# A change to a kernel

A Trainium2 kernel in Tile. Each change is traced through the code before it is run; then its result is given, and at the end why.

## The inputs

From the reference program:

~~~python
D_MODEL = 1024
BATCH = 1
SEQ = 256
DEPTH = 1
DEC_BATCH = 1
DEC_SEQ = 1024
PAST_LEN = 128
N_HEADS = 8
QK_NOPE_DIM = 64
QK_ROPE_DIM = 64
V_HEAD_DIM = 64
Q_LORA_RANK = 384
KV_LORA_RANK = 256
ATTN_WIDTH = N_HEADS * V_HEAD_DIM
ROPE_BASE = 10000.0
Q_BLOCK = 128
CONV_WIDTH = 512
CONV_KERNEL = 31
D_FF = 4 * D_MODEL
NORM_EPS = 1e-6
N_MOD = 6
COL_SPLITS = (
    2 * CONV_WIDTH,
    2 * CONV_WIDTH + Q_LORA_RANK,
    2 * CONV_WIDTH + Q_LORA_RANK + KV_LORA_RANK,
    2 * CONV_WIDTH + Q_LORA_RANK + KV_LORA_RANK + QK_ROPE_DIM,
    2 * CONV_WIDTH + Q_LORA_RANK + KV_LORA_RANK + QK_ROPE_DIM + D_MODEL,
)
IN_COLS = 2 * CONV_WIDTH + Q_LORA_RANK + KV_LORA_RANK + QK_ROPE_DIM + 2 * D_MODEL
kernel_name = "hybrid_conformer_mla_encoder"
_first_inputs = setup_inputs
_narrow_inputs = setup_inputs
~~~

The reference program's inputs, by name, type and shape:

~~~text
x_prompt: float32 [1, 256, 1024]
x_sample: float32 [1, 1024, 1024]
c_prompt: float32 [1, 1024]
c_sample: float32 [1, 1024]
ada_w: float32 [1, 1024, 6144]
ada_b: float32 [1, 6144]
norm_mix_g: float32 [1, 1024]
w_in: float32 [1, 1024, 3776]
q_norm_g: float32 [1, 384]
w_q_up: float32 [1, 384, 1024]
kv_norm_g: float32 [1, 256]
w_kv_up: float32 [1, 256, 1024]
w_attn_o: float32 [1, 512, 1024]
conv_dw: float32 [1, 31, 512]
conv_dw_b: float32 [1, 512]
conv_ln_g: float32 [1, 512]
conv_ln_b: float32 [1, 512]
w_conv_out: float32 [1, 512, 1024]
w_out: float32 [1, 1024, 1024]
norm_mlp_g: float32 [1, 1024]
w_mlp_up: float32 [1, 1024, 4096]
w_mlp_down: float32 [1, 4096, 1024]
final_g: float32 [1024]
~~~

## The kernel

This version passes the check below. Parts that the changes do not touch are left out, as marked.

~~~python
import numpy as np
import concourse.bass as bass
import concourse.tile as tile
from concourse import mybir
from concourse.masks import make_identity
F32 = mybir.dt.float32
F32R = mybir.dt.float32r
AF = mybir.ActivationFunctionType
ALU = mybir.AluOpType
AX = mybir.AxisListType
D = 1024
TS, TP = 1024, 256
T = TS + TP
NT = T // 128
KD = D // 128
FF = 4096
NF = FF // 128
H = 8
QL, KVL, RD = 384, 256, 64
CW, CK, PAD = 512, 31, 15
UW = T + 4 * PAD
ZW = UW - 2 * PAD
EPS = 1e-6
# ... lines 24 to 26 left out
class Stream:
    def __init__(self, raw_bufs):
# ... lines 29 to 32 left out
        self.raws = {}
        self.out = {}
    def add(self, load, split):
        self.req.append((load, split))
        return len(self.req) - 1
    def _dma(self, upto):
        while self.ndma < min(upto, len(self.req)):
            self.raws[self.ndma] = self.req[self.ndma][0]()
            self.ndma += 1
    def _split(self, i):
        self._dma(i + 1)
        self.out[i] = self.req[i][1](self.raws.pop(i))
# ... lines 45 to 47 left out
    def ahead(self, i):
        while self.nsplit <= min(i, len(self.req) - 1):
            self._split(self.nsplit)
        self.prefetch()
    def get(self, i, look=1):
        self.ahead(i)
        self.ahead(i + look)
        return self.out.pop(i)
def encoder_kernel(tc, x_prompt, x_sample, c_prompt, c_sample, ada_w, ada_b, norm_mix_g, w_in,
                   q_norm_g, w_q_up, kv_norm_g, w_kv_up, w_attn_o, conv_dw, conv_dw_b, conv_ln_g,
                   conv_ln_b, w_conv_out, w_out, norm_mlp_g, w_mlp_up, w_mlp_down, final_g,
# ... lines 59 to 62 left out
    def y_rows(t):
        return y_sample[0, t * 128:(t + 1) * 128, :] if t < 8 else y_prompt[0, (t - 8) * 128:(t - 7) * 128, :]
    def chunk_of(t):
        return (t // 4, (t % 4) * 128) if t < 8 else (2, (t - 8) * 128)
    def pool(name, bufs=1, side=None, space=None):
        kw = {}
        if side:
            kw["side"] = side
        if space:
            kw["space"] = space
        if space != bass.MemoryType.DRAM:
            kw["reuse_waits"] = "tile"
        cm = tc.tile_pool(name=name, bufs=bufs, **kw)
        return cm, cm.__enter__()
    def close(cm):
        cm.__exit__(None, None, None)
    dr_cm, dr = pool("dr", space=bass.MemoryType.DRAM)
    co_cm, co = pool("co", side="left")
    wp_cm, wp = pool("wp", side="left")
    ps_cm, ps = pool("ps1", space=bass.MemoryType.PSUM)
    al_cm, al = pool("al", side="right")
    al.tile([128, 56], F32, name="al_pad")
    def bank(tag, name, bufs, shape=(128, 512)):
        return ps.tile(list(shape), F32, tag=tag, name=name, bufs=bufs)
    sig_c = dr.tile([KD, 128, T], F32, name="sig_c")
    sig_a = dr.tile([KD, 128, T], F32, name="sig_a")
    m1_d = dr.tile([KD, 128, T], F32, name="m1_d")
    kr_d = dr.tile([2, 64, T], F32, name="kr_d")
    k_d = dr.tile([4, 2, 128, T], F32, name="k_d")
    o_d = dr.tile([4, 128, T], F32, name="o_d")
# ... lines 93 to 99 stand in the diff
    nc.sync.dma_start(crow[0:8], c_sample.rearrange("o (k p) -> (o k) p", p=128))
    nc.sync.dma_start(crow[8:16], c_prompt.rearrange("o (k p) -> (o k) p", p=128))
    wada = ada_w[0].rearrange("(k p) n -> k p n", p=128)
    ada_raw = {}
    def ada_load(k):
        raw = sp.tile([128, 2048], F32, tag="ar", name="ar", bufs=4)
        nc.sync.dma_start(raw, wada[k][:, 0:2048])
        ada_raw[k] = raw
    ada_load(0)
    ident = co.tile([128, 128], F32, name="ident")
    make_identity(nc, ident)
    neghalf = co.tile([128, 4], F32, name="neghalf")
    nc.gpsimd.memset(neghalf, -0.5)
# ... lines 113 to 120 left out
    for nm, v, n in (("nm", norm_mix_g, 8), ("nl", norm_mlp_g, 8), ("db", conv_dw_b, 4), ("lg", conv_ln_g, 4),
                     ("lb", conv_ln_b, 4), ("qg", q_norm_g, 3), ("kg", kv_norm_g, 2), ("ab", ada_b, 48)):
        vsrc.append((r0, n, v.rearrange("o (k p) -> (o k) p", p=128)))
        VO[nm] = r0
        r0 += n
    def hi_lo(h, l, raw, eng_h="a", eng_l="g"):
        if eng_h == "a":
            nc.scalar.activation(h, raw, AF.Copy)
        else:
            nc.vector.tensor_copy(h, raw)
        e = nc.gpsimd if eng_l == "g" else nc.vector
        e.tensor_tensor(l, raw, h.bitcast(F32), op=ALU.subtract)
    WS = Stream(2)
    def w_load(src, shape):
        def load():
            raw = wp.tile(shape, F32, tag="wr", name="wr", bufs=2)
            nc.sync.dma_start(raw, src)
            return raw
        return load
    def w_add(src, shape, eng_l="g"):
        def split(raw):
            h = wp.tile(shape, F32R, tag="wh", name="wh", bufs=2)
            l = wp.tile(shape, F32R, tag="wl", name="wl", bufs=2)
            hi_lo(h, l, raw, "a", eng_l)
            return h, l
        return WS.add(w_load(src, shape), split)
    def rstd_of(out, ss, inv_n):
        nc.gpsimd.tensor_scalar(out, ss, inv_n, EPS, op0=ALU.mult, op1=ALU.add)
        nc.gpsimd.tensor_tensor(out, out, neghalf[:, 0:out.shape[1]], op=ALU.pow)
# ... lines 150 to 152 left out
    cps = bank("t", "cps", 4, (128, 16))
# ... lines 154 to 157 left out
    vt = co.tile([128, 81], F32, name="vt")
    def v_turn():
        vps = bank("t", "vps", 4, (128, 81))
        nc.tensor.transpose(vps, vrow, ident[:81, :81])
        nc.vector.tensor_copy(vt, vps)
    def vcol(nm, k):
        return vt[:, VO[nm] + k:VO[nm] + k + 1]
    mods = [co.tile([128, 8, 2], F32, name=f"mod{m}") for m in range(6)]
    def mod_finish(m, rows_ps, mp):
        rows = mp.tile([128, 512], F32, tag="rows", name="rows", bufs=1)
        nc.scalar.activation(rows, rows_ps, AF.Copy)
        def turn():
            mps = bank("t", "mps", 4)
# ... lines 171 to 173 left out
            for i in range(2):
# ... lines 175 to 177 left out
                nc.vector.tensor_tensor(dst, pv[:, i, :, :, 0:2], bias, op=ALU.add)
# ... lines 179 to 181 left out
    def gate_rows(m, i, mp):
        gps = bank("t", "gps", 4, (16, 128))
# ... lines 184 to 187 left out
    def gate_bc(t, i, g):
        src = g_d[i].rearrange("(k g) d -> g k d", g=2)[g]
        nc.sync.dma_start(t.rearrange("p (k d) -> p k d", d=128), src.partition_broadcast(128))
    def scale_gain(m, nm, out):
        g = vt[:, VO[nm]:VO[nm] + 8].unsqueeze(2).to_broadcast([128, 8, 2])
        nc.vector.scalar_tensor_tensor(out=out, in0=mods[m], scalar=1.0, in1=g, op0=ALU.add, op1=ALU.mult)
    h_cm, hp = pool("h1", side="right")
    Hh = [hp.tile([128, KD, n], F32R, name=f"Hh{c}") for c, (_, n) in enumerate(CH)]
    Hl = [hp.tile([128, KD, n], F32R, name=f"Hl{c}") for c, (_, n) in enumerate(CH)]
    xp_cm, xp = pool("xp", side="right")
    xts = {}
    xrs = {}
    def x_load(t):
        xt = xp.tile([128, D], F32, tag="xt", name="xt", bufs=8)
        nc.sync.dma_start(xt, x_rows(t))
        xts[t] = xt
    def x_norm(t):
        xt = xts[t]
        junk = xp.tile([128, D], F32, tag="junk", name="junk", bufs=1)
        ss = co.tile([128, 1], F32, tag="ss", name="ss", bufs=8)
        nc.scalar.activation(junk, xt, AF.Square, accum_out=ss)
        rs = co.tile([128, 1], F32, tag="rs", name="rs", bufs=8)
        rstd_of(rs, ss, 1.0 / D)
        xrs[t] = rs
    def x_scale(t):
        nc.vector.tensor_scalar(xts[t], xts[t], xrs[t], None, op0=ALU.mult)
    def modulate(dst_h, dst_l, pst, a, b, fp, n, eng_l):
        hf = fp.tile([128, 512 if fp is xp else n], F32, tag="hf", name="hf", bufs=2)
        nc.scalar.activation(hf[:, :n], pst, AF.Identity, bias=b, scale=a)
        hi_lo(dst_h, dst_l, hf[:, :n], "v", eng_l)
# ... lines 218 to 222 left out
    for half in (1, 0):
        COLS += [GC0 + half * D + m * 128 for m in range(KD)]
# ... lines 225 to 227 left out
    aps = bank("t", "aps", 4)
    for k in range(8):
        raw = ada_raw.pop(k)
        for n in range(4):
            ada_products(aps, k, n, raw[:, n * 512:(n + 1) * 512])
        if k + 4 < 8:
            ada_load(k + 4)
        if k == 3:
            for r0, n, src in vsrc:
                nc.sync.dma_start(vrow[r0:r0 + n], src)
# ... lines 238 to 242 left out
    A1 = co.tile([128, 8, 2], F32, name="A1")
# ... lines 244 to 248 left out
    scale_gain(1, "nm", A1)
# ... lines 250 to 261 left out
    def h_turn(c, k):
        t0, n = CH[c]
        g = GROUP[c]
        pst = bank("t", "xt_ps", 4)
# ... lines 266 to 269 left out
    def passes(o, wh, wl, xh, xl, first, last):
        nc.tensor.matmul(o, lhsT=wh, rhs=xh, start=first, stop=False)
# ... lines 272 to 280 left out
    def fmajor(w, Xh, Xl, nk, between=None):
        wh, wl = w
# ... lines 283 to 313 left out
    for c in range(2):
        for k in range(KD):
            for i in range(2):
                wh, wl = w_first[i]
# ... lines 318 to 321 left out
    for k in range(KD):
        wh, wl = w_first[0]
# ... lines 324 to 342 left out
        def f():
            if t == 0:
                nc.vector.tensor_scalar(z[j], u[j][:, 0:ZW], dwt[:, j, 0:1], vcol("db", j), op0=ALU.mult, op1=ALU.add)
            else:
                nc.vector.scalar_tensor_tensor(out=z[j], in0=u[j][:, t:t + ZW], scalar=dwt[:, j, t:t + 1], in1=z[j],
                                               op0=ALU.mult, op1=ALU.add)
            return 1.45
        return f
    AS = Stream(6)
    for m in (2, 4):
        for i in range(16):
            src = wada[i // 2][:, m * D + (i % 2) * D:m * D + (i % 2) * D + D]
            def load(src=src):
                raw = ad.tile([128, D], F32, tag="ar", name="adr", bufs=6)
# ... lines 357 to 383 left out
    def between(c, half):
        tick(TB if c < 2 else TB / 2)
    for j in range(4):
# ... lines 387 to 390 left out
        else:
# ... lines 392 to 394 left out
            wh, wl = w_first[1]
# ... lines 396 to 402 left out
    def ln_stats(t):
# ... lines 404 to 406 left out
        def f():
            zps = bank("t", "zps", 4)
            for j in range(4):
                nc.tensor.transpose(zps[:, j * 128:(j + 1) * 128], z[j][:, zc:zc + 128], ident)
            st = co.tile([128, 6], F32, tag="st", name="st", bufs=4)
            mv = co.tile([128, 2], F32, tag="mv", name="mv", bufs=4)
            nc.vector.bn_stats(st, zps)
            nc.vector.bn_aggr(mv, st)
            rs = co.tile([128, 1], F32, tag="rs", name="rs", bufs=8)
            rstd_of(rs, mv[:, 1:2], 1.0)
            keep.update(zps=zps, mv=mv, rs=rs)
            return 1.2
# ... lines 419 to 427 left out
        def f():
            pst = bank("t", "zt_ps", 4)
            for i in range(n // 128):
                nc.tensor.transpose(pst[:, i * 128:(i + 1) * 128], ln[t0 // 128 + i][:, j * 128:(j + 1) * 128], ident)
            sg = zsp.tile([128, 512], F32, tag="zsg", name="zsg", bufs=2)
            nc.scalar.activation(sg[:, :n], pst[:, :n], AF.Sigmoid, scale=vcol("lg", j), bias=vcol("lb", j))
            yv = zsp.tile([128, 512], F32, tag="zy", name="zy", bufs=2)
            nc.vector.tensor_scalar(yv[:, :n], pst[:, :n], vcol("lg", j), vcol("lb", j), op0=ALU.mult, op1=ALU.add)
            nc.gpsimd.tensor_tensor(yv[:, :n], yv[:, :n], sg[:, :n], op=ALU.mult)
            keep["yv"] = yv
            return 1.2
# ... lines 439 to 489 left out
    NKV = KVL + RD
# ... lines 491 to 496 left out
    def kv_split(k):
        wh = kvw.tile([128, NKV], F32R, name=f"kvh{k}")
        wl = kvw.tile([128, NKV], F32R, name=f"kvl{k}")
# ... lines 500 to 524 left out
    def q_split(raw):
        wh = qsp.tile([128, 3, 128], F32R, tag="wqh", name="wqh", bufs=2)
        wl = qsp.tile([128, 3, 128], F32R, tag="wql", name="wql", bufs=2)
# ... lines 528 to 533 left out
    for h in range(H):
        def load(h=h):
            raw = qsp.tile([128, 3, 128], F32, tag="wqr", name="wqr", bufs=2)
# ... lines 537 to 554 left out
    def q_wsplit(k):
        wh, wl = q_h[:, k, :], q_l[:, k, :]
# ... lines 557 to 559 left out
    def qa_products(part, t):
# ... lines 561 to 563 left out
        for k in range(KD):
            xh, xl = Hh[c][:, k, o:o + 128], Hl[c][:, k, o:o + 128]
            wh, wl = whl[k]
# ... lines 567 to 570 left out
        ss = co.tile([128, 1], F32, tag="ss", name="ss", bufs=8)
        nc.scalar.activation(qs[:, :nrm], pq[:, :nrm], AF.Square, accum_out=ss)
        rs = co.tile([128, 1], F32, tag="rs", name="rs", bufs=8)
# ... lines 574 to 604 left out
    for part in (1, 0):
        for t in range(NT):
# ... lines 607 to 612 left out
            if part == 0 and t == 0:
# ... lines 614 to 617 left out
                def wk_load(k):
                    raw = wk.tile([128, 1024], F32, tag="wkr", name="wkr", bufs=1)
# ... lines 620 to 627 left out
            if part == 0 and t in (2, 5):
                k = t // 3
                wh = wk.tile([128, 2, H, 64], F32R, name=f"wkh{k}")
                wl = wk.tile([128, 2, H, 64], F32R, name=f"wkl{k}")
# ... lines 632 to 640 left out
    at_cm, at = pool("at", side="right")
# ... lines 642 to 686 left out
    def emit_q2(n):
# ... lines 688 to 691 left out
        tg = "" if w == 512 else "p"
# ... lines 693 to 696 left out
        sums = co.tile([128, 4], F32, tag="sums", name="sums", bufs=3)
# ... lines 698 to 705 left out
    def emit_s2(n):
# ... lines 707 to 710 left out
        kk = slice(TS, T)
# ... lines 712 to 716 left out
        nm = co.tile([128, 2], F32, tag="nm2", name="nm2", bufs=2)
        nc.vector.tensor_reduce(nm, S.rearrange("p (i k) -> p i k", i=2), axis=AX.X, op=ALU.max, negate=True)
        for i in range(2):
            def exp(i=i):
                P = a2.tile([128, TP], F32, tag="Pp", name="Pp", bufs=2)
                st_[n]["P"].append(P)
                nc.scalar.activation(P, S[:, i * TP:(i + 1) * TP], AF.Exp, bias=nm[:, i:i + 1], scale=1.0,
                                     accum_out=st_[n]["sums"][:, i:i + 1])
            late.append([exp, 0])
    def emit_s(n, i):
# ... lines 727 to 731 left out
        for b in range(0, kn, 512):
            e = min(512, kn - b)
            kk = slice(k0 + b, k0 + b + e)
# ... lines 735 to 737 left out
        nm = co.tile([128, 1], F32, tag="nm", name="nm", bufs=8)
        nc.vector.reduce_max(nm, S[:, :kn], axis=AX.X, negate=True)
        def exp():
            P = a2.tile([128, TS], F32, tag="P", name="P", bufs=8)
            st_[n]["P"].append(P)
            nc.scalar.activation(P[:, :kn], S[:, :kn], AF.Exp, bias=nm, scale=1.0,
                                 accum_out=st_[n]["sums"][:, i:i + 1])
# ... lines 745 to 783 left out
    def emit_r(n):
# ... lines 785 to 793 left out
        src = r_d[h, t0 // 128:t0 // 128 + nq, :].rearrange("t p -> (t p)")
# ... lines 795 to 809 left out
    for j in range(4):
# ... lines 811 to 813 left out
        for c, (t0, n) in enumerate(CH):
            for k in range(2):
                wh = kvw2[k][0][:, 0, 2 * j:2 * j + 2, :].rearrange("p h d -> p (h d)")
                wl = kvw2[k][1][:, 0, 2 * j:2 * j + 2, :].rearrange("p h d -> p (h d)")
                passes(outs[c], wh, wl, kn_h[:, k, t0:t0 + n], kn_l[:, k, t0:t0 + n], k == 0, k == 1)
        if j == 0:
            qa_turn(*prev)
            for i in range(2):
                src = slice(64 * i, 64 * i + 64)
# ... lines 823 to 837 left out
    for t in range(NT):
        tok = slice(t * 128, (t + 1) * 128)
        pv = bank("t", "vps2", 4)
        for k in range(2):
            wh = kvw2[k][0][:, 1].rearrange("p h d -> p (h d)")
            wl = kvw2[k][1][:, 1].rearrange("p h d -> p (h d)")
# ... lines 844 to 865 left out
    ev = {}
# ... lines 867 to 901 left out
    def wo_req(k):
        def split(raw):
            p_ = wo_pool[k // 4]
            wh = p_.tile([128, 1024], F32R, name=f"woh{k}")
            wl = p_.tile([128, 1024], F32R, name=f"wol{k}")
# ... lines 907 to 937 left out
    def open_o0():
        nonlocal wp, o1
        wp, o1 = late_pools["wp"][1], late_pools["o1"][1]
# ... lines 941 to 957 left out
        for f, args in ev.get(g, []):
# ... lines 959 to 973 left out
    mc_cm, mcp = pool("mc", side="right")
# ... lines 975 to 978 left out
    o2_cm, o2 = pool("o2", side="right")
# ... lines 980 to 986 left out
    gl = {}
    def gates_load(i):
# ... lines 989 to 996 left out
        gl[i] = (ga, m1)
# ... lines 998 to 1002 left out
    for i, (m, c) in enumerate(MC):
# ... lines 1004 to 1006 left out
        wh, wl = wm[m]
        pb = bank("b", "ao_ps", 8)
        for k in range(4):
            passes(pb[:, :n], wh[:, k, :], wl[:, k, :], Oh[c][:, k, :], Ol[c][:, k, :], k == 0, k == 3)
        gates_load(i + 2)
        ga, m1 = gl.pop(i)
        nc.vector.tensor_mul(ga[:, :n], pb[:, :n], ga[:, :n])
        nc.vector.tensor_tensor(m1[:, :n], m1[:, :n], ga[:, :n], op=ALU.add)
        if mix_late:
            mix_late.pop(0)()
        mix_late.append(lambda c=c, m=m, n=n, m1=m1: hi_lo(Mh[c][:, m, :], Ml[c][:, m, :], m1[:, :n], "a", "v"))
        if i == 3:
            WS.ahead(R_ao[2])
        if c == 2 and 2 <= m < 6:
            wo[m - 2] = WS.get(R_wo[m - 2], 0)
    mix_late.pop(0)()
    close(o2_cm)
    close(late_pools["o1"][0])
    w2_cm, wo_pool[1] = pool("w2", side="right")
    for k in range(4, 8):
        wo[k] = WS.get(R_wo[k], 0)
    x1_cm, x1p = pool("x1", side="left")
    ORDER = [2, 0, 1]
    wup = w_mlp_up[0].rearrange("(k p) n -> p k n", p=128)
    wdn = w_mlp_down[0].rearrange("(k p) n -> k p n", p=128)
    NP = NF // 2
# ... lines 1033 to 1037 left out
    tiles = [(c, i0, i) for c in ORDER for i0 in range(0, CH[c][1], 256) for i in range(2)]
    xin = {}
    def x1_load(q):
# ... lines 1041 to 1044 left out
        xt = x1p.tile([128, D], F32, tag="x1", name="x1", bufs=5)
        nc.sync.dma_start(xt, x_rows(t))
        xin[q] = xt
    def wo_products(q, ks, pp, beside=None):
        c, i0, i = tiles[q]
        o = i0 + i * 128
        for k in ks:
            mh, ml = Mh[c][:, k, o:o + 128], Ml[c][:, k, o:o + 128]
            for s, (a, b) in enumerate(((mh, 0), (mh, 1), (ml, 0))):
                for hf in range(2):
                    nc.tensor.matmul(pp[hf], lhsT=a, rhs=wo[k][b][:, hf * 512:hf * 512 + 512],
# ... lines 1056 to 1058 left out
    def wo_tile(q, pp):
# ... lines 1060 to 1062 left out
        if i0 == 0 and i == 0 and c != 1:
            gbc = x1p.tile([128, D], F32, tag="gbc", name="gbc", bufs=1)
            gate_bc(gbc, 0, GROUP[c])
            gbcs[GROUP[c]] = gbc
        gbc = gbcs[GROUP[c]]
        xt = xin.pop(q)
        tm = x1p.tile([128, D], F32, tag="tm", name="tm", bufs=2)
        for hf in range(2):
            nc.vector.tensor_mul(tm[:, hf * 512:hf * 512 + 512], pp[hf], gbc[:, hf * 512:hf * 512 + 512])
        nc.vector.tensor_add(xt, xt, tm)
        nc.sync.dma_start(x1_d[t], xt)
        ss = co.tile([128, 1], F32, tag="ss", name="ss", bufs=8)
        nc.scalar.activation(tm, xt, AF.Square, accum_out=ss)
        rs = co.tile([128, 1], F32, tag="rs", name="rs", bufs=8)
        rstd_of(rs, ss, 1.0 / D)
        return xt, rs
    def h2_scale(xs):
        for xt, rs in xs:
            nc.vector.tensor_scalar(xt, xt, rs, None, op0=ALU.mult)
        return [xt for xt, _ in xs]
    def h2_group(c, i0, xs, ks=range(KD)):
        g = GROUP[c]
        for k in ks:
            pst = bank("b", "x1t_ps", 8, (128, 256))
# ... lines 1087 to 1093 left out
    for q in range(0, len(tiles), 2):
        if pend:
            pend = (pend[0], pend[1], h2_scale(pend[2]))
        pp = [[bank("b", "wo_ps", 8) for _ in range(2)] for _ in range(2)]
# ... lines 1098 to 1105 left out
        if q == len(tiles) - 2:
            WS.ahead(R_up[1])
# ... lines 1108 to 1113 left out
    def plain(out, ws, fi, c):
        for k in range(KD):
            wh, wl = ws[k // 4]
            cols = slice(fi * 128, fi * 128 + 128)
            passes(out, wh[:, k % 4, cols], wl[:, k % 4, cols], Mh[c][:, k, :], Ml[c][:, k, :], k == 0, k == KD - 1)
    def up_bank():
        return bank("b", "up_ps", 8)
    def plain_c2(ws):
        o = up_bank()
        for fi in range(2):
            plain(o[:, fi * 256:fi * 256 + 256], ws, fi, 2)
        return o
    def plain_c(ws, fi, c):
        o = up_bank()
        plain(o, ws, fi, c)
        return o
    pm0 = plain_c2(w0)
    po = {(0, 0): plain_c(w0, 0, 0)}
# ... lines 1132 to 1135 left out
    wu_cm, wu = pool("wu", side="left")
    ev_cm, ev = pool("ev", side="left")
    T_cm, Tp = pool("T", side="right")
    ring = {"j": 2}
    def ring_pair(shape, names):
        slot = ring["j"] % 5
        ring["j"] += 1
        p_, bufs = (wp, 2) if slot < 2 else (wu, 3)
        return [p_.tile(shape, F32R, tag=tg, name=nm, bufs=bufs) for tg, nm in zip(("wh", "wl"), names)]
    def split_w(raw, shape, e="g"):
        h, l = ring_pair(shape, ("wh", "wl"))
        hi_lo(h, l, raw, "a", e)
        return h, l
    def raw_load(src, shape):
        raw = wp.tile(shape, F32, tag="wr", name="wr", bufs=2)
# ... lines 1151 to 1169 stand in the diff
    def p_ab(i, half):
        prep[i]["w"]["AB"[half]] = split_w(prep[i]["raw"][half], [128, 4, 256], "v" if i < 3 else "g")
    def p_sum(i, second):
        ra, rb = prep[i]["raw"]
        a11, a21, a12, a22 = ra[:, :, 0:128], ra[:, :, 128:256], rb[:, :, 0:128], rb[:, :, 128:256]
        s = wu.tile([128, 2, 4, 128], F32, tag="sr", name="sr", bufs=2)
        if second:
            nc.vector.tensor_tensor(s[:, 0], a11, a21, op=ALU.subtract)
            nc.vector.tensor_tensor(s[:, 1], a12, prep[i]["s12"][:, 1], op=ALU.subtract)
            prep[i]["s34"] = s
        else:
            nc.vector.tensor_tensor(s[:, 0], a21, a22, op=ALU.add)
            nc.vector.tensor_tensor(s[:, 1], s[:, 0], a11, op=ALU.subtract)
            prep[i]["s12"] = s
    def p_split(i, second):
        prep[i]["w"]["S34" if second else "S12"] = split_w(prep[i]["s34" if second else "s12"], [128, 2, 4, 128],
                                                         "v" if i < 3 else "g")
    p_load(1)
    up_out_c2(0, pm0)
    p_ab(1, 0)
    up_out(0, 0, po[0, 0])
    p_ab(1, 1)
    p_load(2)
    po[1, 0] = plain_c(w0, 1, 0)
    for fi in range(2):
        po[fi, 1] = plain_c(w0, fi, 1)
    w1 = [prep[1]["w"][x] for x in "AB"]
    for fi in range(2):
        po[2 + fi, 1] = plain_c(w1, fi, 1)
    pm1 = plain_c2(w1)
    for fi in range(2):
        po[2 + fi, 0] = plain_c(w1, fi, 0)
    TT_ = {n: [Tp.tile([128, 4, 512], F32R, name=f"T{n}{x}") for x in "hl"] for n in (1, 2, 4)}
    TT_[3] = [Mh[1][:, 0:4, :], Ml[1][:, 0:4, :]]
    def ev_tile(tag):
        return ev.tile([128, 512], F32, tag=tag, name=tag, bufs=1)
    def b_raw(c, k, t):
        nc.vector.tensor_tensor(t, Mh[c][:, k, :].bitcast(F32), Ml[c][:, k, :].bitcast(F32), op=ALU.add)
        return t
    late_lo = []
    def t_lo():
        while late_lo:
            late_lo.pop(0)()
    def t_split(n, k, t):
        h, l = TT_[n][0][:, k, :], TT_[n][1][:, k, :]
        nc.scalar.activation(h, t, AF.Copy)
        late_lo.append(lambda: nc.vector.tensor_tensor(l, t, h.bitcast(F32), op=ALU.subtract))
    def t_first(k):
        b11 = b_raw(0, k, ev_tile("p1"))
        b12 = b_raw(1, k, ev_tile("u2"))
        t_lo()
        nc.vector.tensor_tensor(b11, b12, b11, op=ALU.subtract)
        t_split(1, k, b11)
        b22 = b_raw(1, k + 4, ev_tile("q"))
        nc.vector.tensor_tensor(b22, b22, b11, op=ALU.subtract)
        t_lo()
        t_split(2, k, b22)
        b21 = b_raw(0, k + 4, r_tile("br"))
        nc.vector.tensor_tensor(b21, b21, b22, op=ALU.subtract)
        t_lo()
        t_split(4, k, b21)
    def t_third(k):
        b12 = b_raw(1, k, ev_tile("u2"))
        b22 = b_raw(1, k + 4, r_tile("br"))
        t_lo()
        nc.vector.tensor_tensor(b22, b22, b12, op=ALU.subtract)
        t_split(3, k, b22)
    t_first(0)
    up_out(1, 0, po[1, 0])
    t_first(1)
    p_ab(2, 0)
    up_out(0, 1, po[0, 1])
    t_first(2)
    up_out(1, 1, po[1, 1])
    t_first(3)
    p_ab(2, 1)
    p_sum(2, False)
    for fi in range(2):
# ... lines 1248 to 1257 stand in the diff
            for s, (l_, r_) in enumerate(((at_(w[0], k), xh), (at_(w[0], k), xl), (at_(w[1], k), xh))):
                nc.tensor.matmul(out, lhsT=l_, rhs=r_[:, k, :], start=(a and s == 0), stop=(b and s == 2),
                                 skip_group_check=more)
    def up_pair(i, after):
        w = prep[i]["w"]
        f0 = lambda t, k: t[:, k, 0:128]
        f1 = lambda t, k: t[:, k, 128:256]
        s0 = lambda t, k: t[:, 0, k, :]
        s1_ = lambda t, k: t[:, 1, k, :]
        B = {(r, c): [M[c][:, 4 * r:4 * r + 4, :] for M in (Mh, Ml)] for r in range(2) for c in range(2)}
        X = up_bank()
        prod(X, w["A"], f0, *B[0, 0], True, False, True)
        p1 = ev_tile("p1")
        nc.scalar.activation(p1, X, AF.Copy)
# ... lines 1272 to 1275 left out
        up_out(2 * i, 0, X)
# ... lines 1277 to 1280 left out
        nc.vector.tensor_tensor(u2, Y, p1, op=ALU.add)
# ... lines 1282 to 1286 left out
        nc.vector.tensor_tensor(q, Y, p1, op=ALU.add)
        c22 = r_tile()
        nc.vector.tensor_tensor(c22, V, q, op=ALU.add)
        plain(pm[:, 256:512], (w["A"], w["B"]), 1, 2)
        up_out(2 * i + 1, 1, c22, c22)
        up_out_c2(i, pm)
        after(3)
        prod(Y, w["B"], f1, *TT_[4], False, True, True)
        c21 = r_tile()
        nc.vector.tensor_tensor(c21, Y, p1, op=ALU.add)
        up_out(2 * i + 1, 0, c21, c21)
        after(4)
        prod(V, w["S34"], s1_, Mh[1][:, 4:8, :], Ml[1][:, 4:8, :], False, True, True)
        c12 = r_tile()
# ... lines 1301 to 1477 stand in the diff
    close(late_pools["wp"][0])
    close(al_cm)
    close(co_cm)
    close(dr_cm)
def _constants():
    f = np.float32
    half = RD // 2
    inv = (f(10000.0) ** (-np.arange(0, RD, 2, dtype=f) / f(RD))).astype(f)
    ang = np.arange(TS, dtype=f)[:, None] * inv[None, :]
    cos, sin = np.cos(ang).astype(f), np.sin(ang).astype(f)
    sc = f(128 ** -0.5)
    rope_c = np.full((128, TS), sc, f)
    rope_c[64:96] = cos.T * sc
    rope_c[96:128] = cos.T * sc
    rope_s = np.concatenate([-sin.T * sc, sin.T * sc], 0).astype(f)
    kcos = np.concatenate([cos, cos], 1)
    ksin = np.concatenate([-sin, sin], 1)
    assert half == 32
    return {"rope_c": rope_c, "rope_s": rope_s, "kcos": kcos, "ksin": ksin}
_INS = ["x_prompt", "x_sample", "c_prompt", "c_sample", "ada_w", "ada_b", "norm_mix_g", "w_in", "q_norm_g",
        "w_q_up", "kv_norm_g", "w_kv_up", "w_attn_o", "conv_dw", "conv_dw_b", "conv_ln_g", "conv_ln_b",
        "w_conv_out", "w_out", "norm_mlp_g", "w_mlp_up", "w_mlp_down", "final_g"]
_OUTS = [((1, 256, 1024), "float32"), ((1, 1024, 1024), "float32")]
def kernel(**inputs):
    import numpy as _np
    import concourse.bacc as _bacc
# ... lines 1504 to 1510 stand in the diff
    for name, v in given.items():
        a = _np.ascontiguousarray(v)
        arrays[f"in_{name}_dram"] = a
        args.append(nc.dram_tensor(f"in_{name}_dram", a.shape, _mybir.dt.from_np(a.dtype), kind="ExternalInput").ap())
    for i, (shape, dtype) in enumerate(_OUTS):
        dt = _mybir.dt.from_np(_np.dtype(dtype))
        args.append(nc.dram_tensor(f"out_{i}_dram", shape, dt, kind="ExternalOutput").ap())
    with _tile.TileContext(nc) as tc:
        with tc.manual_schedule():
            encoder_kernel(tc, *args)
    r = _run(nc, [arrays], core_ids=[0])
    return tuple(r.results[0][f"out_{i}_dram"] for i in range(len(_OUTS)))
~~~

## The check

Each version is built for the chip and then run in the instruction-level simulator with its race detector on. The run must end, and the outputs must be finite and agree with the reference within bounds. A version can fail by a data race, a semaphore race, a deadlock, NaN or inf, wrong values, a read of memory that it has not written, or a refusal by the build. The simulator fills memory that was never written with NaN and refuses most reads of bytes that still belong to an earlier tile. Tile gives a tile its slot at its first write; tiles of one tag take their slots in the order in which the code first writes them, while other ready work may be reordered; a deadlock over slots is found when the kernel is built.

## Change 1, to the kernel above

~~~diff
--- before.py
+++ after.py
@@ -93,7 +93,10 @@
     r_d = dr.tile([H, NT, 128], F32, name="r_d")
     x1_d = dr.tile([NT, 128, D], F32, name="x1_d")
     g_d = dr.tile([2, 16, 128], F32, name="g_d")
-    up_d = dr.tile([NF, 128, T], F32, name="up_d")
+    UO = ["S2", "A11", "S1", "A12", "S4", "S3", "A22"]
+    us_d = {n: dr.tile([NF // 2, 128, 512], F32, name=f"us{n}_d") for n in UO}
+    uc_d = dr.tile([NF, 128, TP], F32, name="uc_d")
+    td_d = dr.tile([NF // 2, 128, 2, D], F32, name="td_d")
     cc_cm, cc = pool("cc", side="left")
     sp_cm, sp = pool("sp", side="left")
     crow = sp.tile([16, 128], F32, name="crow")
@@ -1151,19 +1154,69 @@
         nc.sync.dma_start(raw, src)
         return raw
     def r_tile(name="r"):
-        return ev.tile([128, 512], F32, tag="r", name=name, bufs=5)
+        return ev.tile([128, 512], F32, tag="r", name=name, bufs=6)
     def relu_sq(r, src):
         nc.scalar.activation(r, src, AF.Relu)
         nc.scalar.activation(r, r, AF.Square)
+    held = {}
     def up_out(f, c, src, r=None):
+        i, e = f // 2, f % 2
         r = r_tile() if r is None else r
         relu_sq(r, src)
-        nc.scalar.dma_start(up_d[f][:, c * 512:c * 512 + 512], r)
+        blk = {(0, 0): "A11", (1, 0): "A12", (0, 1): "A21", (1, 1): "A22"}[e, c]
+        if i >= 3:
+            held[i, blk] = r
+        if i < 3 or blk != "A21":
+            nc.scalar.dma_start(us_d["S3" if blk == "A21" else blk][i], r)
     def up_out_c2(i, src):
         r = r_tile()
         relu_sq(r, src)
-        for fi in range(2):
-            nc.scalar.dma_start(up_d[2 * i + fi][:, 1024:T], r[:, fi * 256:fi * 256 + 256])
+        nc.scalar.dma_start(uc_d[2 * i:2 * i + 2].rearrange("f p t -> p f t"), r.rearrange("p (f t) -> p f t", f=2))
+    def u_sums(a11, a12, a21, a22):
+        nc.vector.tensor_tensor(a22, a21, a22, op=ALU.add)
+        nc.vector.tensor_tensor(a21, a11, a21, op=ALU.subtract)
+        nc.vector.tensor_tensor(a11, a22, a11, op=ALU.subtract)
+        nc.vector.tensor_tensor(a12, a12, a11, op=ALU.subtract)
+    def u_store(i, a11, a12, a21, a22):
+        for n, t in (("S2", a11), ("S1", a22), ("S4", a12), ("S3", a21)):
+            nc.sync.dma_start(us_d[n][i], t)
+    def u_held(i):
+        return [held.pop((i, n)) for n in ("A11", "A12", "A21", "A22")]
+    wd_ie = w_mlp_down[0].rearrange("(i e p) n -> i p e n", e=2, p=128)
+    units = [("u", 0), ("u", 1), ("u", 2)] + [("w", i) for i in range(NF // 2)]
+    pre = {"n": 0}
+    def unit_step():
+        n, ph = divmod(pre["n"], 4)
+        pre["n"] += 1
+        if n > len(units):
+            return
+        if ph == 0 and n > 0:
+            k, i = units[n - 1]
+            t = pre["t"]
+            if k == "u":
+                u_store(i, *[t[:, j, :] for j in range(4)])
+            else:
+                nc.sync.dma_start(td_d[i], t.rearrange("p (e x) n -> p e (x n)", e=2))
+        if n >= len(units):
+            return
+        k, i = units[n]
+        if ph == 0:
+            t = pre["t"] = ev.tile([128, 4, 512], F32, tag="tw", name="tw", bufs=1)
+            if k == "u":
+                for j, nm in enumerate(("A11", "A12", "S3", "A22")):
+                    nc.sync.dma_start(t[:, j, :], us_d[nm][i])
+            else:
+                nc.sync.dma_start(t.rearrange("p (e x) n -> p e (x n)", e=2), wd_ie[i])
+        q = [pre["t"][:, j, :] for j in range(4)]
+        if k == "u":
+            if ph == 2:
+                u_sums(*q)
+        elif ph == 2:
+            nc.vector.tensor_tensor(q[3], q[3], q[1], op=ALU.subtract)
+            nc.vector.tensor_tensor(q[1], q[1], q[0], op=ALU.subtract)
+        elif ph == 3:
+            nc.vector.tensor_tensor(q[0], q[3], q[0], op=ALU.add)
+            nc.vector.tensor_tensor(q[2], q[0], q[2], op=ALU.subtract)
     prep = {}
     def p_load(i):
         prep[i] = {"raw": [raw_load(up_src(i, half), [128, 4, 256]) for half in range(2)], "w": {}}
@@ -1248,10 +1301,8 @@
         up_out(2 + fi, 1, po[2 + fi, 1])
     p_split(2, False)
     t_third(0)
-    up_out_c2(1, pm1)
     p_sum(2, True)
     t_lo()
-    up_out(2, 0, po[2, 0])
     def prod(out, w, at_, xh, xl, first, last, more=False):
         for k in range(4):
             a, b = k == 0 and first, k == 3 and last
@@ -1301,177 +1352,256 @@
         nc.vector.tensor_tensor(c12, V, u2, op=ALU.add)
         up_out(2 * i, 1, c12, c12)
         after(5)
-    dn = {}
-    def wd_load(f):
-        if f < NF:
-            dn["w", f] = raw_load(wdn[f], [128, 1024])
-    def g_load(f):
-        if f < NF:
-            dn["g", f] = wu.tile([128, T], F32, tag="sr", name="gr", bufs=2)
-            nc.sync.dma_start(dn["g", f], up_d[f])
-    def wd_split(f):
-        dn["W", f] = split_w(dn.pop(("w", f)), [128, 1024])
-        wd_load(f + 2)
-    def g_split(f):
-        if f % 5 == 0:
-            h, l = (mcp.tile([128, T], F32R, tag=tg, name=nm, bufs=1) for tg, nm in (("Mh2", "gh"), ("Ml2", "gl")))
+    wd_ei = w_mlp_down[0].rearrange("(i e p) n -> e p i n", e=2, p=128)
+    WO = [("t", 0, 0), ("w", 0, 0), ("t", 0, 512), ("w", 1, 0), ("w", 1, 512), ("t", 1, 512), ("t", 1, 0)]
+    NS = 56
+    NW, NU_ = NS + NF, NS + NF // 4
+    dn = {"w": 0, "u": 0, "ws": 0, "us": 0}
+    raws, outs_ = {}, {}
+    late_p = {}
+    def raw_tile(kind, n):
+        if n < 2:
+            p_, tag, bufs = (wp, "wr", 2) if kind == "w" else (wu, "sr", 2)
         else:
-            h, l = (gD[0].tile([128, T], F32R, tag=tg, name=tg, bufs=4) for tg in ("gh", "gl"))
-        hi_lo(h, l, dn.pop(("g", f)), "a", "g")
-        dn["G", f] = (h, l)
-        g_load(f + 2)
-    gD = []
+            p_, tag, bufs = late_p["raw"], kind + "r2", 3
+        return p_.tile([128, 1024], F32, tag=tag, name=tag, bufs=bufs)
+    def dn_load(kind):
+        n = dn[kind]
+        if n >= (NW if kind == "w" else NU_):
+            return
+        dn[kind] += 1
+        t = raws[kind, n] = raw_tile(kind, n)
+        if n >= NS and kind == "w":
+            nc.sync.dma_start(t, wdn[n - NS])
+            return
+        if n >= NS:
+            f = 4 * (n - NS)
+            nc.sync.dma_start(t.rearrange("p (f t) -> p f t", f=4), uc_d[f:f + 4].rearrange("f p t -> p f t"))
+            return
+        p, a = divmod(n, 8)
+        tv = t.rearrange("p (i n) -> p i n", i=2)
+        if kind == "u":
+            nc.sync.dma_start(tv, us_d[UO[p]][2 * a:2 * a + 2].rearrange("i p t -> p i t"))
+        else:
+            k, e, c = WO[p]
+            src = wd_ei[e][:, 2 * a:2 * a + 2, c:c + 512] if k == "w" else \
+                td_d[2 * a:2 * a + 2, :, e, c:c + 512].rearrange("i p n -> p i n")
+            nc.sync.dma_start(tv, src)
+    def dn_split(kind):
+        k2 = kind + "s"
+        n = dn[k2]
+        if n >= (NW if kind == "w" else NU_):
+            return
+        dn[k2] += 1
+        if kind == "w":
+            h, l = ring_pair([128, 1024], ("wh", "wl"))
+        elif n % 5 == 0:
+            h, l = (mcp.tile([128, 1024], F32R, tag=tg, name=nm, bufs=1) for tg, nm in (("Mh2", "gh"), ("Ml2", "gl")))
+        else:
+            h, l = (late_p["gD"].tile([128, 1024], F32R, tag=tg, name=tg, bufs=4) for tg in ("gh", "gl"))
+        hi_lo(h, l, raws.pop((kind, n)), "a", "v")
+        outs_[kind, n] = (h, l)
+        if late_p:
+            dn_load(kind)
     for i in range(2, NP):
         last = i == NP - 1
         def after(step, i=i, last=last):
             if i == 2 and step == 0:
-                up_out(3, 0, po[3, 0])
-                t_third(1)
-                t_third(2)
+                for k in range(1, 4):
+                    t_third(k)
                 t_lo()
             elif i == 2 and step == 1:
-                t_third(3)
-                t_lo()
+                up_out_c2(1, pm1)
+                up_out(2, 0, po[2, 0])
+            elif i == 2 and step == 2:
+                up_out(3, 0, po[3, 0])
             if step == 0:
                 p_split(i, True)
                 if last:
-                    wd_load(0)
-                    wd_load(1)
-                    g_load(0)
+                    dn_load("w")
+                    dn_load("w")
+                    dn_load("u")
                 else:
                     p_load(i + 1)
             elif step == 1:
-                wd_split(0) if last else p_ab(i + 1, 0)
+                dn_split("w") if last else p_ab(i + 1, 0)
             elif step == 2:
-                g_load(1) if last else p_sum(i + 1, False)
+                dn_load("u") if last else p_sum(i + 1, False)
             elif step == 3:
-                g_split(0) if last else p_sum(i + 1, True)
+                dn_split("u") if last else p_sum(i + 1, True)
             elif step == 4:
-                wd_split(1) if last else p_ab(i + 1, 1)
+                dn_split("w") if last else p_ab(i + 1, 1)
             elif not last:
                 p_split(i + 1, False)
+            if i > 3 and step == 1:
+                hs = held[i - 1, ""] = u_held(i - 1)
+                u_sums(*hs)
+            elif i > 3 and step == 2:
+                u_store(i - 1, *held.pop((i - 1, "")))
+            if i > 2:
+                unit_step()
         up_pair(i, after)
     close(T_cm)
     close(mx_cm)
+    cb_cm, cb = pool("cb", side="right")
+    ra_cm, late_p["raw"] = pool("ra", side="right")
+    gd_cm, late_p["gD"] = pool("gD", side="right")
+    Ut = cb.tile([128, 4, 512], F32, name="Ut")
+    Wt = cb.tile([128, 4, 512], F32, name="Wt")
+    for _ in range(3):
+        dn_load("w")
+        dn_load("u")
+    dn_split("u")
+    hs = u_held(NP - 1)
+    u_sums(*hs)
+    u_store(NP - 1, *hs)
     close(ev_cm)
-    ac_cm, ac = pool("ac", side="right")
-    acc = [ac.tile([128, D], F32, name=f"acc{t}") for t in range(NT)]
-    gd_cm, gd_ = pool("gD", side="right")
-    gD.append(gd_)
     fi_cm, fp = pool("f", side="left")
     g2 = [fp.tile([128, D], F32, name=f"g2_{g}") for g in range(2)]
     fg = fp.tile([128, D], F32, name="fg")
-    for g in range(2):
-        gate_bc(g2[g], 1, g)
-    nc.sync.dma_start(fg, final_g.partition_broadcast(128))
     base, fin = {}, {}
     def base_load(t):
-        if t < NT:
-            base[t] = fp.tile([128, D], F32, tag="fx", name="fx", bufs=5)
-            nc.sync.dma_start(base[t], x1_d[t])
-    def mlp_down(fs, evac, between, early=0):
-        nf = len(fs)
-        ws = {}
-        steps = [(t, range(3)) for t in range(early)] + [(t, range(3, nf)) for t in range(early)]
-        steps += [(t, range(nf)) for t in range(early, NT)]
-        banks = {}
-        for n, (t, part) in enumerate(steps):
-            o = t * 128
-            if t not in banks:
-                banks[t] = [bank("b", "dn_ps", 8) for _ in range(2)]
-            pds = banks[t]
-            order = [(i, hf) for i in part for hf in range(2)] if early and t == 0 else \
-                [(i, hf) for hf in range(2) for i in part]
-            for i, hf in order:
-                if i not in ws:
-                    ws[i] = dn.pop(("W", fs[i]))
-                gh, gl_ = (g[:, o:o + 128] for g in dn["G", fs[i]])
-                wdh, wdl = (w[:, hf * 512:hf * 512 + 512] for w in ws[i])
-                for s, (l_, r_) in enumerate(((gh, wdh), (gh, wdl), (gl_, wdh))):
-                    nc.tensor.matmul(pds[hf], lhsT=l_, rhs=r_, start=(i == 0 and s == 0), stop=(i == nf - 1 and s == 2),
-                                     skip_group_check=bool(early))
-            if part[-1] == nf - 1:
-                evac(t, pds)
-            between(n)
-        for f in fs:
-            dn.pop(("G", f))
-    def down_acc(first):
-        def evac(t, pds):
-            for hf in range(2):
-                cs = slice(hf * 512, hf * 512 + 512)
-                if first:
-                    nc.vector.tensor_copy(acc[t][:, cs], pds[hf])
-                else:
-                    nc.vector.tensor_add(acc[t][:, cs], acc[t][:, cs], pds[hf])
-        return evac
+        base[t] = cb.tile([128, D], F32, tag="fx", name="fx", bufs=6)
+        nc.sync.dma_start(base[t], x1_d[t])
+    def tm_tile():
+        return fp.tile([128, D], F32, tag="sq", name="sq", bufs=3)
     def fin_norm(t):
         ss = co.tile([128, 1], F32, tag="ss", name="ss", bufs=8)
-        sq = fp.tile([128, D], F32, tag="sq", name="sq", bufs=2)
-        nc.scalar.activation(sq, acc[t], AF.Square, accum_out=ss)
+        sq = tm_tile()
+        nc.scalar.activation(sq, base[t], AF.Square, accum_out=ss)
         rs = co.tile([128, 1], F32, tag="rs", name="rs", bufs=8)
         rstd_of(rs, ss, 1.0 / D)
         fin[t] = rs
-    def fin_out(t, parts=1):
-        w = D // parts
-        for i in range(parts):
-            cs = slice(i * w, i * w + w)
-            nc.vector.scalar_tensor_tensor(out=base[t][:, cs], in0=acc[t][:, cs], scalar=fin[t], in1=fg[:, cs],
-                                           op0=ALU.mult, op1=ALU.mult)
-            nc.sync.dma_start(y_rows(t)[:, cs], base[t][:, cs])
-    def finish(t, pds):
-        gb = g2[0 if t < 8 else 1]
-        if t >= 1:
-            fin_norm(t - 1)
-        if t == NT - 1:
-            ss = co.tile([128, 4], F32, tag="sums", name="ss2", bufs=3)
-            sq = fp.tile([128, D], F32, tag="sq", name="sq", bufs=2)
+    def fin_out(t):
+        nc.vector.scalar_tensor_tensor(out=base[t], in0=base[t], scalar=fin[t], in1=fg, op0=ALU.mult, op1=ALU.mult)
+    def fin_store(t):
+        nc.sync.dma_start(y_rows(t), base[t])
+    LO, HI = slice(0, 512), slice(512, 1024)
+    def gated(t, cs, src, g=0):
+        tm = tm_tile()
+        nc.vector.tensor_mul(tm[:, cs], src, g2[g][:, cs])
+        nc.vector.tensor_add(base[t][:, cs], base[t][:, cs], tm[:, cs])
+    def summed(t, cs, a, b, op):
+        tm = tm_tile()
+        nc.vector.tensor_tensor(tm[:, cs], a, b, op=op)
+        nc.vector.tensor_mul(tm[:, cs], tm[:, cs], g2[0][:, cs])
+        nc.vector.tensor_add(base[t][:, cs], base[t][:, cs], tm[:, cs])
+    PB = {}
+    todo = {}
+    def at(n, f, *args):
+        todo.setdefault(n, []).append((f, args))
+    def y_copy(r):
+        nc.scalar.activation(Ut[:, r, :], PB["P6"][r], AF.Copy)
+    def into(t, r, p):
+        nc.vector.tensor_tensor(t[:, r, :], t[:, r, :], PB[p][r], op=ALU.add)
+    def w_five(r):
+        nc.vector.tensor_tensor(Wt[:, r, :], PB["P5"][r], Ut[:, r, :], op=ALU.add)
+    def first_loads():
+        for g in range(2):
+            gate_bc(g2[g], 1, g)
+        nc.sync.dma_start(fg, final_g.partition_broadcast(128))
+    at(9, first_loads)
+    for t in range(4):
+        at(24 + t, base_load, t)
+    for r in range(4):
+        at(8 + r, y_copy, r)
+        at(16 + r, into, Ut, r, "P1")
+        at(24 + r, w_five, r)
+        at(32 + r, lambda r=r: gated(r, LO, PB["P1"][r]))
+        at(40 + r, lambda r=r: summed(r, HI, PB["P5"][r], Ut[:, r, :], ALU.add))
+        at(42 + r, fin_norm, r)
+        at(43 + r, fin_out, r)
+        at(44 + r, fin_store, r)
+        at(45 + r, base_load, 4 + r)
+        at(48 + r, into, Wt, r, "P7")
+        at(48 + r, into, Ut, r, "P7")
+        at(51 + r, lambda r=r: gated(4 + r, HI, Wt[:, r, :]))
+        at(56 + 2 * r, lambda r=r: summed(4 + r, LO, Ut[:, r, :], PB["P4"][r], ALU.subtract))
+        at(60 + 2 * r, fin_norm, 4 + r)
+        at(62 + 2 * r, fin_out, 4 + r)
+        at(64 + 2 * r, fin_store, 4 + r)
+    at(62, base_load, 8)
+    at(64, base_load, 9)
+    def run_todo(n):
+        for f, args in todo.pop(n, []):
+            f(*args)
+    def block(o, l_, r_, start, stop):
+        for s_, (a, b) in enumerate(((0, 0), (0, 1), (1, 0))):
+            nc.tensor.matmul(o, lhsT=l_[a], rhs=r_[b], start=start and s_ == 0, stop=stop and s_ == 2,
+                             skip_group_check=True)
+    def ahead(n):
+        while dn["ws"] <= n:
+            dn_split("w")
+            if dn["us"] <= (n if n < NS else NS + (n - NS) // 4):
+                dn_split("u")
+    PO = ["P6", "P1", "P5", "P2", "P3", "P7", "P4"]
+    MORE = {"P2": "P1", "P3": "P5"}
+    for n in range(NS):
+        p, a = PO[n // 8], n % 8
+        if a == 0:
+            PB[p] = PB[MORE[p]] if p in MORE else [bank("b", "dn_ps", 8) for _ in range(4)]
+        wt, gt = outs_.pop(("w", n)), outs_.pop(("u", n))
+        for kk in range(2):
+            for r in range(4):
+                o = kk * 512 + r * 128
+                block(PB[p][r], [x[:, o:o + 128] for x in gt], [x[:, kk * 512:kk * 512 + 512] for x in wt],
+                      a == 0 and kk == 0 and p not in MORE, a == 7 and kk == 1 and p not in ("P1", "P5"))
+        ahead(n + (3 if n >= NS - 4 else 2))
+        run_todo(n)
+    pc = [[bank("b", "dn_ps", 8) for _ in range(2)] for _ in range(2)]
+    wsp = {}
+    def c2_part(f, b, lo, hi):
+        if f not in wsp:
+            wsp[f] = outs_.pop(("w", NS + f))
+        gt = outs_["u", NS + f // 4]
+        o = (f % 4) * 256 + b * 128
+        hf, q = lo // 512, lo % 512
+        block(pc[b][hf][:, q:q + hi - lo], [x[:, o:o + 128] for x in gt], [x[:, lo:hi] for x in wsp[f]],
+              f == 0, f == NF - 1)
+    NL = 5
+    for f in range(NF - NL):
+        for b in range(2):
             for hf in range(2):
-                cs = slice(hf * 512, hf * 512 + 512)
-                nc.vector.tensor_add(acc[t][:, cs], acc[t][:, cs], pds[hf])
-                nc.vector.tensor_mul(acc[t][:, cs], acc[t][:, cs], gb[:, cs])
-                nc.vector.tensor_add(acc[t][:, cs], acc[t][:, cs], base[t][:, cs])
-                nc.scalar.activation(sq[:, cs], acc[t][:, cs], AF.Square, accum_out=ss[:, hf:hf + 1])
-                if hf == 0:
-                    nc.gpsimd.tensor_scalar(ss[:, 2:3], ss[:, 0:1], 1.0 / D, EPS, op0=ALU.mult, op1=ALU.add)
-            fin_out(t - 1)
-            rs = co.tile([128, 1], F32, tag="rs", name="rs", bufs=8)
-            nc.gpsimd.tensor_scalar(rs, ss[:, 1:2], 1.0 / D, ss[:, 2:3], op0=ALU.mult, op1=ALU.add)
-            nc.gpsimd.tensor_tensor(rs, rs, neghalf[:, 0:1], op=ALU.pow)
-            fin[t] = rs
-            fin_out(t, 2)
-            return
+                c2_part(f, b, hf * 512, hf * 512 + 512)
+        ahead(NS + f + 3)
+        run_todo(NS + f)
+    ahead(NW - 1)
+    for f in range(NF - NL, NF):
         for hf in range(2):
-            cs = slice(hf * 512, hf * 512 + 512)
-            nc.vector.tensor_add(acc[t][:, cs], acc[t][:, cs], pds[hf])
-            if t >= 2 and hf == 0:
-                fin_out(t - 2)
-        nc.vector.tensor_mul(acc[t], acc[t], gb)
-        (nc.vector if t == NT - 2 else nc.gpsimd).tensor_tensor(acc[t], acc[t], base[t], op=ALU.add)
-        if t == NT - 2:
-            fin_out(t - 1)
-        base_load(t + 3)
-    chunks = [[0]] + [[f, f + 1] for f in range(1, NF - 5, 2)] + [list(range(NF - 5, NF))]
-    def both_split(f):
-        if f != 1:
-            wd_split(f)
-        g_split(f)
-    for n, fs in enumerate(chunks):
-        final = n == len(chunks) - 1
-        ahead = [] if final else list(chunks[n + 1])[:3]
-        places = {0: [0, 3], 1: [1, 5], 2: [0, 3, 6]}[0 if n == 0 else len(ahead) - 1 if ahead else 1]
-        def between(t, ahead=ahead, places=places, n=n, final=final):
-            if ahead and t in places:
-                both_split(ahead[places.index(t)])
-            if n == len(chunks) - 2 and t == 7:
-                for b in range(3):
-                    base_load(b)
-        if final:
-            for f in fs[3:]:
-                both_split(f)
-        mlp_down(fs, finish if final else down_acc(n == 0), between, 3 if final else 0)
+            c2_part(f, 0, hf * 512, hf * 512 + 512)
+    for cs in (LO, HI):
+        gated(8, cs, pc[0][cs.start // 512], 1)
+    fin_norm(8)
+    for lo, hi in ((0, 512), (512, 768), (768, 1024)):
+        for f in range(NF - NL, NF):
+            c2_part(f, 1, lo, hi)
+    ss = co.tile([128, 4], F32, tag="sums", name="ss2", bufs=3)
+    eps = ss[:, 3:4]
+    nc.vector.tensor_mul(base[8], base[8], fg)
+    nc.scalar.activation(base[8], base[8], AF.Copy, scale=fin[8])
+    fin_store(8)
+    sq, xt = tm_tile(), base[9]
+    for i, cs in enumerate((slice(0, 512), slice(512, 768), slice(768, 1024))):
+        p0 = cs.start % 512
+        nc.vector.tensor_mul(sq[:, cs], pc[1][cs.start // 512][:, p0:p0 + cs.stop - cs.start], g2[1][:, cs])
+        nc.vector.tensor_add(xt[:, cs], xt[:, cs], sq[:, cs])
+        nc.scalar.activation(sq[:, cs], xt[:, cs], AF.Square, accum_out=ss[:, i:i + 1])
+        if i == 0:
+            nc.gpsimd.tensor_scalar(eps, ss[:, 0:1], 1.0 / D, EPS, op0=ALU.mult, op1=ALU.add)
+        elif i == 1:
+            nc.gpsimd.tensor_scalar(eps, ss[:, 1:2], 1.0 / D, eps, op0=ALU.mult, op1=ALU.add)
+    rs = co.tile([128, 1], F32, tag="rs", name="rs", bufs=8)
+    nc.gpsimd.tensor_scalar(rs, ss[:, 2:3], 1.0 / D, eps, op0=ALU.mult, op1=ALU.add)
+    nc.gpsimd.tensor_tensor(rs, rs, neghalf[:, 0:1], op=ALU.pow)
+    nc.vector.tensor_mul(xt, xt, fg)
+    nc.scalar.activation(xt[:, HI], xt[:, HI], AF.Copy, scale=rs)
+    nc.scalar.dma_start(y_rows(9)[:, HI], xt[:, HI])
+    nc.vector.tensor_scalar(xt[:, LO], xt[:, LO], rs, None, op0=ALU.mult)
+    nc.sync.dma_start(y_rows(9)[:, LO], xt[:, LO])
     close(fi_cm)
     close(gd_cm)
-    close(ac_cm)
+    close(ra_cm)
+    close(cb_cm)
     close(mc_cm)
     close(wu_cm)
     close(ps_cm)
@@ -1504,7 +1634,7 @@
     import concourse.tile as _tile
     from concourse import mybir as _mybir
     from concourse.bass_utils import run_bass_kernel_spmd as _run
-    nc = _bacc.Bacc("TRN2", target_bir_lowering=False, num_devices=1)
+    nc = _bacc.Bacc("TRN2", target_bir_lowering=False, num_devices=1, dynamic_dma_scratch_size=8192)
     given = {n: inputs[n] for n in _INS}
     given.update(_constants())
     arrays, args = {}, []
~~~

### Trace

1. Hunks in order.
 - DRAM: `up_d` becomes `us_d` (7 arrays), `uc_d` and `td_d`.
 - `r_tile` goes from 5 to 6 bufs. `up_out` and `up_out_c2` store to the new arrays. `held`, `u_sums`, `u_store` and `unit_step` (tag `tw`, 8 KiB) are new.
 - `up_out_c2(1, pm1)` and `up_out(2, 0, ...)` leave the prologue.
 - The tail is rewritten: `dn_load`, `dn_split`, a seven-product block scheme P1–P7, then a plain product for the last 256 tokens. Pools `cb` and `ra` are new, and `gD` and `f` are resized.
 - The scratch argument becomes 8192.

2. Algebra on the activation side. `blk` names A by rows c (token chunk) and columns e (parity of f). `u_sums` gives a22=A21+A22=S1, a21=A11-A21=S3, a11=S1-A11=S2, a12=A12-S2=S4. `u_store` writes S2 from a11, S1 from a22, S4 from a12 and S3 from a21. For i<3, A21 is parked in `us_d["S3"]`; `unit_step` reads it back third, in the a21 position, and then overwrites it. This agrees.

3. Algebra on the weight side. `tw` holds q0=B11, q1=B12, q2=B21, q3=B22. Phase 2 gives q3=B22-B12=T3 and q1=B12-B11=T1. Phase 3 gives q0=T3+B11=T2 and q2=T2-B21=T4. `WO` reads T2, B11, T1, B21, B22, T3, T4 against `UO` S2, A11, S1, A12, S4, S3, A22, which is P6, P1, P5, P2, P3, P7, P4, the order of `PO`.

4. Recombination.
 - `Ut`=P6 at 8+r, plus P1 at 16+r (U2). `Wt`=P5+U2 at 24+r.
 - C11=P1+P2 is read at 32+r; C12=(P5+P3)+U2 at 40+r. P7 is added to both at 48+r.
 - C22=`Wt` at 51+r; C21=`Ut`-P4 from 56+2r.
 `Ut` is changed at 48+r only after its C12 use at 40+r. The values close.

5. Does `unit_step` finish? It is called for i=3..15 with steps 0..5, given the six steps that `after` names: 78 calls, indices 0..77. There are 19 units of 4 phases, so the last store falls at index 76, inside the count. Unit u2 loads at index 8 (i=4), after pair 2 stored its blocks. `td_d[0:2]` is stored by index 20, before `dn_load("w")` of pair 15. `td_d[14:16]` is read by w7, loaded after the loop.

6. Can held `r` tiles exhaust 6 slots? A pair takes five: A11, c22, the c2 tile, c21, c12. Four are held until the next pair's step 2. With pair i in five of the slots, the next A11 takes the sixth and the next c22 the slot of pair i's c2 tile, which is not held. The c2 tile after them needs `u_store(i - 1, ...)`, emitted at step 2. No `after(2)` is printed between `c22 = r_tile()` and `after(3)`, so it lies earlier, in an omitted line. Pair 15 is drained after the loop by `u_held(NP - 1)`. The order is free of a cycle.

7. Moved evacuations. Eight `b` banks: the ten prologue products put pm1 in bank 7, po[2,0] in 0 and po[3,0] in 1. Pair 2 starts at bank 2, whose owner po[1,0] is already out. X, Y, V and pm take 2..5; 7, 0 and 1 are emptied at steps 1 and 2 of pair 2, before pair 3. `t_third` for k = 1 to 3 now runs wholly at step 0, earlier than before.

8. PSUM in the tail. P6 0–3, P1 4–7, P5 0–3 (read at 8+r first), P7 4–7 (C11 read by 35), P4 0–3 (C12 read by 43), pc 4–7 (P7 read by 51). P1 and P5 are read before their stop flag; the Trainium skill's PSUM page allows a synchronised read of a partial sum mid-group, and an engine read does not touch `has_written`. P2 and P3 then continue with `start` false. Each block output fills a whole bank, so one `first_mm` per bank is right. In pc the last five f write sub-ranges with no new start, so no bits are cleared.

9. Space, in KiB per partition. Loop: `ev` +2 +8, `sr` 2×(5→4) = -2, scratch -8 if the former size was 16: 26,624 - 16,384 = 10,240 bytes up and 2,048 + 8,192 = 10,240 down, net 0. Tail: right 40+24+32=96 against 80; left max(26, 24) against 40. The sum is 122 against 120, less 2 for `sr` and 8 for scratch. It fits on the printed sizes.

10. Raw slots for w. w0, w1 are in `wr`; w2, w3, w4 fill `wr2` (3 bufs). Splitting w2 loads w5 into w2's slot. The ring of five pairs holds at most n+1..n+3 live, and exactly w27..w31 (relative) after `ahead(NW - 1)`. That fits.

11. Raw slots for u. u2, u3, u4 fill `ur2`; then `dn_split("u")` splits u1, which sat in `sr`, and `dn_load` asks for u5. That is a fourth tile in three slots, whose slot frees only at u2's split, written later. Does it hang? u2 is already loaded, and its split needs a free `gD` slot and nothing behind u5 on the sync queue. So u5 merely waits.

12. The same lead near the end. At n=53, `ahead(56)` splits u56 and loads u60, which needs u57's slot. u57 is split only in `ahead(60)` (f=1), after w60. w60 is loaded at n=54, behind u60 in the code. If the sync queue kept strict code order, u60 would wait for u57's split, that for w60's split on ScalarE, and that for w60's DMA behind u60: a cycle. But the check's rule fixes first-write order only within a tag and lets other ready work be reordered. w60 is of tag `wr2` and ready once w57 is split, so it may pass u60. The rule therefore breaks the cycle, unless `manual_schedule` pins the queue; no printed line shows that.

13. c2 indexing. `uc_d` is stored per pair as `p f t`, and read four f at a time into `p (f t)`; `(f % 4) * 256 + b * 128` matches. u63 is split by `ahead(84)` at f=25, before f=28. `run_todo` reaches 82, past the last key 70.

14. Finish. Six `fx` slots: base 6 reuses base 0's (stored at 44, loaded at 47), and 8 and 9 reuse 2 and 3. The last tile's ss parts cover 512+256+256 columns; `eps` chains ss0/D+EPS, +ss1/D, then +ss2/D, then pow -0.5. GpSimd touches SBUF only. Each PSUM-reading VectorE op has one PSUM input. `AF.Copy` with `scale=fin[8]` is a per-partition pointer, which the ScalarE page allows. `def at` rebinds the old pool name, whose printed work is over.

15. Weighing. Algebra, banks, slots of `r`, space and DRAM order close. The riskiest new access is the u60 load, one tile ahead of its three slots; it closes through the freedom of w60, another tag, to go first. A slot deadlock at build is the one live alternative. The forecast is a pass.

Verdict before the run: it passes the check (chance of passing: 66 in 100).

### Result

The version deadlocked.

~~~text
DeadlockException: Deadlock detected!
Tile ur2_15252 (needed by I-15253, InstDMACopy from kernel.py::1379) is waiting for a slot of tag 'ur2' (without tag= or offset=, a tile's tag is its name) of pool 'ra' (bufs=3); all of that tag's slots are held by ur2_15160, ur2_15201, ur2_15213.
If the tiles on a line above must be live at the same time, raise bufs= for their tag or give some of them another tag.
  line 1648, in kernel: with _tile.TileContext(nc) as tc:
~~~

## Trying a fix

Step 12 found this cycle. I-15253, line 1379, is the `uc_d` load of u60 into `ur2_15252`; u57, u58 and u59 hold the three slots. The queue keeps code order, so w60 cannot pass. One prologue u load fewer removes the extra lead without space.

~~~diff
--- before.py
+++ after.py
@@ -1449,7 +1449,8 @@
     Ut = cb.tile([128, 4, 512], F32, name="Ut")
     Wt = cb.tile([128, 4, 512], F32, name="Wt")
-    for _ in range(3):
+    for _ in range(2):
         dn_load("w")
         dn_load("u")
+    dn_load("w")
     dn_split("u")
     hs = u_held(NP - 1)
~~~

Splitting u1 now loads u4, and each later split of u(n) loads u(n+3) into the slot it has just freed. u60 therefore follows the split of u57, after w60 was loaded. All 64 u tiles are still loaded, the last at the split of u60, and no pool grows. The remaining risk is a fault that the deadlock hid, in the rewritten tail's values, races or partial PSUM reads; recounting its banks and products found none. Chance of passing: 77 in 100.

The patched version passed the check.

The run confirms that the build completes and the outputs agree with the reference; the patched version was not run on a chip. The patch cures the fault: all 64 u tiles are still loaded, u2 to u63 in the same three slots. It gives up only the early request, which had put u n+4 in the queue before u n+1 was split. The try's "prologue" means the loads after the pair loop. No other printed place needs mending.

## Why change 1 failed

The deciding rule is that DMAs issued on `nc.sync` kept their code order, although their tiles have different tags. The splits kept theirs on ScalarE too, so u57's split stayed behind w60's. Both follow from the message together with `tc.manual_schedule()`. A load that waits for a slot then also holds back every load written behind it, so none of those may be needed to free the slot.

Before the change, `wd_split(f)` and `g_split(f)` split tile f and then asked for f + 2, with two bufs each. Each load took the slot that its own split had just freed, and one weight tile was used with one activation tile throughout.

On a chip. The build stops while the instructions are being ordered, so no program exists and nothing reaches a chip.

The trace in hindsight. Step 12 went wrong. It found the cycle and then dissolved it with "it may pass u60", assuming that a load of another tag could be moved ahead on the same queue. The check's sentence allows reordering in general, but the printed build line is `with tc.manual_schedule():`, and both loads come from `nc.sync.dma_start` in `dn_load`. The step left that line as an exception instead of letting it decide.

Step 11 closed u5 correctly and saw the extra lead of one tile. Step 15 then called the u60 load closed and kept a slot deadlock only as an alternative. The patched version removes nothing but that lead, and it passes.

To carry over. When two prefetch streams share one DMA queue under `tc.manual_schedule()`, count each stream's lead against its bufs, and recheck where their consumption ratio changes: a load that waits for a slot must not stand ahead of a load that the slot's release depends on.
